# A change to a kernel

A Trainium2 kernel in raw Bass. Each change is traced through the code before it is run; then its result is given, and at the end why.

## The inputs

From the reference program:

~~~python
D_MODEL = 1024
BATCH = 1
SEQ = 512
DEPTH = 1
N_META = 16
CHUNK = 64
N_PAD = CHUNK - N_META
GLA_HEADS = 4
GLA_DK = 128
GLA_DV = 256
GLA_KEY = GLA_HEADS * GLA_DK
GLA_VAL = GLA_HEADS * GLA_DV
GATE_RANK = 16
GATE_TAU = 16.0
SSM_WIDTH = D_MODEL
SSM_GROUP = 16
SSM_GROUPS = SSM_WIDTH // SSM_GROUP
SSM_STATE = 64
D_FF = 4 * D_MODEL
EPS = 1e-6
Q_END = GLA_KEY
K_END = Q_END + GLA_KEY
V_END = K_END + GLA_VAL
R_END = V_END + GLA_VAL
A_END = R_END + GATE_RANK
U_END = A_END + SSM_WIDTH
G1_END = U_END + D_MODEL
IN_WIDTH = G1_END + D_MODEL
N_HEADS = 8
QK_NOPE_DIM = 64
QK_ROPE_DIM = 32
V_HEAD_DIM = 64
Q_LORA_RANK = 384
KV_LORA_RANK = 256
ROPE_BASE = 10000.0
Q_BLOCK = 128
QK_DIM = QK_NOPE_DIM + QK_ROPE_DIM
ATTN_WIDTH = N_HEADS * V_HEAD_DIM
CONV_CHANNELS = 512
CONV_KERNEL = 31
N_GROUPS = 4
EXPERTS_PER_GROUP = 8
TOP_K_IN_GROUP = 2
D_EXPERT = 128
IN_COLS = Q_LORA_RANK + KV_LORA_RANK + QK_ROPE_DIM + 2 * CONV_CHANNELS + 2 * D_MODEL
def setup_inputs(seed=0):
    out = dict(first_inputs(seed))
    for name, value in second_inputs(seed + 1).items():
        if name != "x":
            out[name + "_2"] = value
    return out
def setup_inputs(seed=0):
    import zlib
    import numpy as np
    out = dict(_drawn_inputs(seed))
    spreads = {}
    factors = {'a_re': 8.0,
     'b_re': 3.301,
     'b_im': 3.365,
     'c_re': 3.314,
     'c_im': 3.359,
     'b_glu': 4.515,
     'ada_b_2': 5.447,
     'norm1_g_2': 8.0,
     'norm2_g_2': 8.0,
     'q_norm_g_2': 8.0,
     'w_uq_2': 4.716,
     'kv_norm_g_2': 8.0,
     'conv_b_2': 8.0,
     'conv_ln_g_2': 8.0,
     'conv_ln_b_2': 8.0,
     'router_group_b_2': 8.0,
     'router_expert_b_2': 8.0,
     'final_norm_g_2': 2.754}
    for name, (base, spread) in spreads.items():
        noise = np.random.default_rng([zlib.crc32(name.encode()), seed]).standard_normal(out[name].shape)
        drawn = base * np.exp(spread * noise) if base else spread * noise
        out[name] = __import__('jax').numpy.asarray(drawn.astype(out[name].dtype))
    for name, factor in factors.items():
        out[name] = (out[name] * factor).astype(out[name].dtype)
    return out
~~~

## The kernel

This version passes the check below. Parts that the changes do not touch are left out, as marked.

~~~python
from contextlib import ExitStack
import math
import numpy as np
import concourse.bass as bass
from concourse import mybir
F32 = mybir.dt.float32
I32 = mybir.dt.int32
U32 = mybir.dt.uint32
F32R = mybir.dt.float32r
BF16 = mybir.dt.bfloat16
ALU = mybir.AluOpType
ACT = mybir.ActivationFunctionType
# ... lines 13 to 36 left out
PLAN = ([("k", i) for i in range(2)] + [("v", i) for i in range(4)] + [("q", i) for i in range(2)]
        + [("u", i) for i in range(4)] + [("r", i) for i in range(4)] + [("zg", i) for i in range(4)]
        + [("zs", 0), ("zs", 1)] + [("og", i) for i in range(4)])
for _j in range(4):
    PLAN += [("glua", _j), ("glub", _j)] + ([("zs", _j + 1)] if _j in (1, 2) else [])
PLAN += [("wo", i) for i in range(4)]
_a = 0
for _h in range(2):
    for _i in range(16):
        PLAN.append(("f1", 8 * _h + _i) if _i < 8 else ("f2", 8 * _h + _i - 8))
        if _i % 4 != 3:
            PLAN.append(("ada", _a))
            _a += 1
PLAN += [("cin", i) for i in range(4)] + [("lat", i) for i in range(3)]
PLAN += [("ga", i) for i in range(4)] + [("gc", i) for i in range(4)]
PLAN += [("uq", 0), ("uq", 1), ("kv", 0), ("oa", 0), ("oa", 1), ("oc", 0), ("oc", 1)] + [("wo2", i) for i in range(4)]
NU = len(PLAN)
# ... lines 54 to 66 left out
SPL = [n for n in range(NU) if PLAN[n][0] not in WHOLE]
ORDER = {n: k for k, n in enumerate(SPL)}
UNIT = {p: n for n, p in enumerate(PLAN)}
POOL_LOW = {UNIT[p] for p in [("zg", i) for i in range(4)] + [("zs", 0), ("zs", 1)] + [("cin", 3)]
# ... lines 71 to 88 left out
    def wait_ge(self, sem, value):
        if value > self.met.get(sem.name, 0):
            self.g.wait_ge(sem, value)
            self.met[sem.name] = value
# ... lines 93 to 100 left out
        before = self.tenant.get(i)
# ... lines 102 to 110 left out
    def at(self, *tile):
        return self.banks[self.place[tile]][:, :]
def program(nc, W, wmoe, mcst, vecs, cst, xT, wal, wgu, bc, rw, posr, posc, xslot, yslot, prep, bbar, ushuf, yshuf, out):
    ctx = ExitStack()
    with ctx:
# ... lines 116 to 141 left out
        def at(*name):
            if not counted:
                return values.get(name, (pe_done, 0))
            return values[name]
# ... lines 146 to 207 left out
        X, nrm, Z = tile("x", 4096, 8, 512), tile("norm_tmp", 8192, 4, 512), tile("z", 10240, 8, 512)
        rs, x2 = nrm[:, 3, :], tile("x_square", 36872, 512)
        rx, z4 = small[:, 16:20], small[:, 20:24]
# ... lines 211 to 240 left out
        OHL, OHT = nrm[:, 3, :].rearrange("p (m s) -> p m s", m=4), con("reset")[:, 0:512]
# ... lines 242 to 259 left out
        TK, TC = (slice(0, 256), slice(256, 512)), (slice(0, 2), slice(2, 4))
# ... lines 261 to 295 left out
        def tensor(g):
# ... lines 297 to 343 left out
            halves = [(n, xnh[:, :, lo:hi], xnl[:, :, lo:hi]) for n, (lo, hi) in enumerate(HALVES)]
# ... lines 345 to 347 left out
            for k in range(8):
                p.wait_ge(*at("sq", k))
                mm(ba, ones, sq[:, k % 4, 0:512], k == 0, k == 7)
                mm(bb[:, 0:16], ones, sq[:, k % 4, 512:NT], k == 0, k == 7).then_inc(*p.sig(("ms", 0), ("ms", 1), ("summed", k)))
# ... lines 352 to 355 left out
            for h, (lo, hi) in enumerate(HALVES):
                b = fresh("alow", h)[0:16, 0:hi - lo]
                p.wait_ge(*at("wal"))
                for k in range(8):
                    t = three(b, walh[:, k, :], wall[:, k, :], xnh[:, k, lo:hi], xnl[:, k, lo:hi], k == 0, k == 7)
                t.then_inc(*p.sig(("alow", h)))
                banks.close("alow", h)
            for half in range(2):
                for kg in range(2):
                    n = UNIT["v", 2 * half + kg]
                    wh, wl = weights(n, 4, 2048)
                    p.wait_ge(*at("low", n))
                    for m in range(5):
                        lo, hi = (16 + 128 * m, 144 + 128 * m) if m < 4 else (0, 16)
                        b = fresh("v", half, m) if kg == 0 else banks.at("v", half, m)
                        b = b if m < 4 else b[0:16, :]
                        for k in range(4):
                            t = three(b, xnh[:, 4 * kg + k, lo:hi], xnl[:, 4 * kg + k, lo:hi], wh[:, k, :], wl[:, k, :],
                                      kg == 0 and k == 0, kg == 1 and k == 3)
                        t.then_inc(*p.sig(("v", half, m), ("used", n)))
                        if kg:
                            banks.close("v", half, m)
                if half == 0:
                    p.wait_ge(*at("a_low"))
                    p.wait_ge(wgu_landed, 16)
                    for h in range(4):
                        for z, (lo, hi) in enumerate(HALVES):
                            b = fresh("gate", h, z)[:, 0:hi - lo]
                            mm(b, wgut[0:16, 128 * h:128 * h + 128], alow[0:16, lo:hi], True, True).then_inc(*p.sig(("gate", h, z)))
# ... lines 385 to 528 left out
            def sum_by_token(name, x, k=7, first=0):
                b = fresh(name) if k == first else banks.at(name)
                p.wait_ge(*at(name, "square", k))
                for m in range(4):
                    t = mm(b[:, m:m + 1], x[:, 128 * m:128 * m + 128], ones[:, 0:1], k == first and m == 0, k == 7)
                t.then_inc(*p.sig((name,), (name, "summed", k)))
# ... lines 535 to 543 left out
            def sum_half(name, z, x, first=True, last=True):
                b = fresh(name, z) if first else banks.at(name, z)
                for m in range(2):
                    t = mm(b[:, m:m + 1], x[:, 128 * m:128 * m + 128], ones[:, 0:1], first and m == 0, last)
                t.then_inc(*p.sig((name, z)))
                if last:
                    banks.close(name, z)
            def spread_half(name, z):
                b = fresh(name, "scale", z)
                p.wait_ge(*at("inverse", name, z))
                for m in range(2):
                    t = mm(b[:, 128 * m:128 * m + 128], rt4[:, 2 * z + m:2 * z + m + 1].to_broadcast([128, 128]), ident, True, True)
                t.then_inc(*p.sig((name, "scale", z)))
                banks.close(name, "scale", z)
            def in_halves(name, xh, xl, rows, beside):
                for z in range(2):
                    for i in range(2):
# ... lines 561 to 564 left out
                        for k in range(8):
                            p.wait_ge(*at(rows, k, z))
                            for j in range(2):
                                m = slice(128 * j, 128 * j + 128)
                                t = three(grown[j], wh[:, k, m], wl[:, k, m], xh[:, k, TK[z]], xl[:, k, TK[z]], k == 0, k == 7)
# ... lines 570 to 577 left out
            sum_by_token("mix_post", nrm[:, 2, :], first=7)
# ... lines 579 to 588 left out
            for hf in range(2):
                for i in range(16 - 2 * hf):
                    if i < 8:
                        n = 8 * hf + i
                        linear("f1", n, [(0, hh, hl)], each="h_split", after=column)
                        if (hf, i) == (1, 0):
                            b = fresh("ffn_pre")
                            p.wait_ge(*at("ffn_pre", "x_summed", 7))
                            for m in range(4):
                                t = mm(b[:, m:m + 1], x2[:, 128 * m:128 * m + 128], ones[:, 0:1], m == 0, m == 3)
                            t.then_inc(*p.sig(("ffn_pre",)))
                            banks.close("ffn_pre")
                        if (hf, i) == (1, 7):
                            p.end("end", "f1", "pe")
                    else:
                        c, kg = (i - 8) // 2, (i - 8) % 2
                        n = UNIT["f2", 8 * hf + i - 8]
                        wh, wl = weights(n, 8, 2048)
                        p.wait_ge(*at("low", n))
                        p.wait_ge(*at("f_split", 16 * hf + 8 * kg + 7))
                        for j in range(2):
                            b = fresh("f2", hf, 2 * c + j) if kg == 0 else banks.at("f2", hf, 2 * c + j)
                            for k in range(8):
                                t = three(b, wh[:, k, 128 * j:128 * j + 128], wl[:, k, 128 * j:128 * j + 128],
                                          fh[:, 8 * kg + k, :], fl[:, 8 * kg + k, :], kg == 0 and k == 0, kg == 1 and k == 7)
                                if k == 7:
                                    t.then_inc(*p.sig(("f2", hf, 2 * c + j), ("used", n), ("f_read", hf)))
                                if column:
                                    column(8 * j + k)
                            if kg:
                                banks.close("f2", hf, 2 * c + j)
                    n = UNIT["f1", 8 * hf + i] if i < 8 else UNIT["f2", 8 * hf + i - 8]
                    column = None
                    if PLAN[n + 1][0] == "ada" and PLAN[n + 1][1] % 8 == 7:
                        p.wait_ge(*at("ada_sum", PLAN[n + 1][1]))
                        column = modulation(PLAN[n + 1][1] // 8)
            def row_sum(k, z):
                p.wait_ge(*at("attn_pre", "square", k, z))
                sum_half("attn_pre", z, mt[:, k, TK[z]], k == 0, k == 7)
            for z in range(2):
                for kg in range(2):
                    n = UNIT["f2", 14 + kg]
                    wh, wl = weights(n, 8, 2048)
                    p.wait_ge(*at("low", n))
                    if (z, kg) == (1, 0):
                        p.wait_ge(*at("ada_sum", 23))
                        column = modulation(2)
                    for j in range(2):
                        b = fresh("f2", 1, 6 + j, z) if kg == 0 else banks.at("f2", 1, 6 + j, z)
                        for k in range(8):
                            t = three(b[:, 0:256], wh[:, k, 128 * j:128 * j + 128], wl[:, k, 128 * j:128 * j + 128],
                                      fh[:, 8 * kg + k, TK[z]], fl[:, 8 * kg + k, TK[z]], kg == 0 and k == 0, kg == 1 and k == 7)
                            if k == 7:
# ... lines 642 to 665 stand in the diff
                if (z, i, k) == (0, 1, 7):
                    row_sum(7, 1)
                    spread_half("attn_pre", 1)
            hb = [(0, hh2, hl2)]
            in_halves("cin", hh2, hl2, "h2_split", second_half)
            for i in range(2, 4):
                linear("cin", i, hb)
            for i in range(3):
                linear("lat", i, hb)
                if i == 0:
                    lent["conv"] = banks.take("conv")[1]
            linear("ga", 0, hb)
            sqs = [acc[:, 0, :], acc[:, 1, :], nrm[:, 0, :], nrm[:, 1, :], nrm[:, 2, :]]
            for name, lo, n in (("q_ms", 0, 3), ("kv_ms", 3, 2)):
                b = fresh(name)
                p.wait_ge(*at("lat_square", 4))
                for k in range(lo, lo + n):
                    t = mm(b, ones, sqs[k], k == lo, k == lo + n - 1)
                t.then_inc(*p.sig((name,)))
                banks.close(name)
            for i in range(1, 4):
                linear("ga", i, hb)
            for i in range(4):
                linear("gc", i, hb)
            p.end("end", "gates", "pe")
            for i in range(2):
                p.wait_ge(*at("lat_split", 2))
                linear("uq", i, [(0, qlh, qll)], 3, 1536)
            nkv = UNIT["kv", 0]
            wh, wl = weights(nkv, 2, 2048)
            p.wait_ge(*at("low", nkv))
            p.wait_ge(*at("lat_split", 4))
            for j in range(4):
                b = fresh("kh", j)
                for k in range(2):
                    t = three(b, wh[:, k, 128 * j:128 * j + 128], wl[:, k, 128 * j:128 * j + 128], kvh[:, k, :], kvl[:, k, :], k == 0, k == 1)
                t.then_inc(*p.sig(("kh", j)))
                banks.close("kh", j)
            p.end("end", "heads", "pe")
            def scores(h):
                p.wait_ge(*at("kh_ready"))
                p.wait_ge(*at("nope_ready"))
                p.wait_ge(*at("rope_ready"))
                p.wait_ge(*at("kpe_ready"))
                for m in range(4):
                    b = fresh("s", h, m)
                    mm(b, QH[0:96, h, 128 * m:128 * m + 128], KH[0:96, h, :], True, True).then_inc(*p.sig(("s", h, m), ("scored", h)))
# ... lines 713 to 748 left out
            for pr in range(4):
# ... lines 750 to 754 left out
                if pr == 1:
                    b = fresh("conv_var")
                    p.wait_ge(*at("conv_square"))
                    for c in range(4):
                        t = mm(b, ones, nrm[:, c, :], c == 0, c == 3)
# ... lines 760 to 784 left out
            sum_by_token("moe_pre", nrm[:, 2, :], first=7)
# ... lines 786 to 904 left out
        def scalar(g):
# ... lines 906 to 911 left out
            def next_high(name, i):
                k = ORDER[UNIT[name, i]] + 1
                if k < len(SPL):
                    high(SPL[k])
# ... lines 916 to 932 left out
            for k in range(8):
                a.wait_ge(x_landed[k // 2], 16)
                if k > 3:
                    a.wait_ge(*at("summed", k - 4))
# ... lines 937 to 970 left out
            for h in range(4):
                for z, (lo, hi) in enumerate(HALVES):
                    a.wait_ge(*at("gate", h, z))
                    g.activation(e1[:, h, lo:hi], banks.at("gate", h, z)[:, 0:hi - lo], ACT.Abs, bias=bg[:, h:h + 1]).then_inc(*a.sig(("gate_abs", h, z)))
# ... lines 975 to 1123 left out
            def mixed_high(lo):
                for k in range(lo, lo + 4):
# ... lines 1126 to 1172 left out
            def square(name, k, x):
                if k > 2:
                    a.wait_ge(*at(name, "summed", k - 3))
                g.activation(nrm[:, k % 3, :], x, ACT.Square).then_inc(*a.sig((name, "square", k)))
            def square_half(name, j, z, x):
                a.wait_ge(*(at(name, "added", j - 2, z) if (name, j) in (("mix_post", 6), ("mix_post", 7)) else at(name, "added", j - 2)))
                g.activation(nrm[:, j % 2, TK[z]], x, ACT.Square).then_inc(*a.sig((name, "to_add", j, z)))
            def square_to_add(name, j, x):
                if j > 2:
                    a.wait_ge(*at(name, "added", j - 2))
                g.activation(nrm[:, 2, :] if j == 0 else nrm[:, j % 2, :], x, ACT.Square).then_inc(*a.sig((name, "to_add", j)))
# ... lines 1184 to 1191 left out
            a.wait_ge(*at("end", "glu", "pe"))
            a.wait_ge(*at("end", "glu", "dve"))
            g.activation(cact, vec("c_2"), ACT.Sigmoid).then_inc(*a.sig(("c_sig",)))
            for i in range(4):
                next_high("wo", i)
                if i == 3:
                    root_table()
                for j in (2 * i, 2 * i + 1):
                    b = banks.at("wo", j, 0)
                    a.wait_ge(*at("wo", j, 0))
                    square_to_add("mix_post", j, b)
                    g.activation(Z[:, j, :], b, ACT.Copy).then_inc(*a.sig(("free", "wo", j, 0), ("wo_out", j)))
            root_by_token("mix_post")
            next_high("f1", 0)
            a.wait_ge(*at("end", "wo", "pe"))
            for k in range(8):
                a.wait_ge(*at("ffn_pre", "x", k))
                g.activation(hh[:, k, :], X[:, k, :], ACT.Identity, scale=vec("g_ffn_pre")[:, k:k + 1]).then_inc(*a.sig(("h_high", k)))
            for hf in range(2):
                for i in range(8):
                    if hf or i:
                        next_high("f1", 8 * hf + i)
                    for j in (2 * (8 * hf + i), 2 * (8 * hf + i) + 1):
                        z = j % 2
                        a.wait_ge(*at("relu", j))
                        if hf:
                            a.wait_ge(*at("f_read", 0))
                        g.activation(fh[:, j % 16, :], nrm[:, 2 * z, :], ACT.Square).then_inc(*a.sig(("f_high", j)))
                for i in range(8 - hf):
                    next_high("f2", 8 * hf + i)
                    if i % 2 == 0:
                        continue
                    for j in (i - 1, i):
                        if hf == 0:
                            if j == 0:
                                a.wait_ge(*at("ffn_pre", "x_summed", 7))
                            a.wait_ge(*at("f2", 0, j))
                            g.activation(Z[:, j, :], banks.at("f2", 0, j), ACT.Copy).then_inc(*a.sig(("free", "f2", 0, j), ("f2_half", j)))
                        else:
                            a.wait_ge(*at("f2_out", j))
                            square_to_add("ffn_post", j, Z[:, j, :])
                    if hf and i == 5:
                        root_table()
            def last_square(j, z):
                a.wait_ge(*at("f2_out", j, z))
                square_half("ffn_post", j, z, Z[:, j, TK[z]])
# ... lines 1238 to 1245 stand in the diff
            def h_high(k, z):
                a.wait_ge(*at("h2_value", k, z))
                g.activation(hh2[:, k, TK[z]], mt[:, k, TK[z]], ACT.Identity, bias=ada[0][:, k:k + 1]).then_inc(*a.sig(("h2_high", k, z)))
            def conv_rows(i, z):
                for j in (2 * i, 2 * i + 1):
                    a.wait_ge(*at("cin", j, z))
                    g.activation(CA[:, j, TK[z]], banks.at("cin", j, z)[:, 0:256], ACT.Copy).then_inc(*a.sig(("free", "cin", j, z), ("cin_out", j)))
# ... lines 1253 to 1268 stand in the diff
            root_half("attn_pre", 1)
            for k in range(8):
                h_high(k, 1)
            conv_rows(1, 0)
            next_high("cin", 1)
            conv_rows(0, 1)
            conv_rows(1, 1)
            next_high("cin", 2)
            def conv_gate(i):
                for j in (2 * i, 2 * i + 1):
                    a.wait_ge(*at("cin", j, 0))
                    a.wait_ge(*at("conv_zero"))
                    g.activation(CU[:, j - 4, 30:542], banks.at("cin", j, 0), ACT.Sigmoid).then_inc(*a.sig(("free", "cin", j, 0), ("cin_out", j)))
            a.wait_ge(*at("angles"))
            g.activation(TR[:, 1, :], TR[:, 2, :], ACT.Sin).then_inc(*a.sig(("sin",)))
            g.activation(TR[:, 0, :], TR[:, 2, :], ACT.Abs).then_inc(*a.sig(("cos_abs",)))
            a.wait_ge(*at("cos_angle"))
            g.activation(TR[:, 0, :], TR[:, 0, :], ACT.Sin).then_inc(*a.sig(("cos",)))
            conv_gate(2)
            next_high("cin", 3)
            conv_gate(3)
            for i in range(3):
                next_high("lat", i)
                for j in (2 * i, 2 * i + 1):
                    if j < 5:
                        a.wait_ge(*at("lat", j, 0))
                        g.activation(LAT[:, j, :], banks.at("lat", j, 0), ACT.Copy).then_inc(*a.sig(("free", "lat", j, 0), ("lat_out", j)))
            sqs = [acc[:, 0, :], acc[:, 1, :], nrm[:, 0, :], nrm[:, 1, :], nrm[:, 2, :]]
            for k in range(5):
                a.wait_ge(*at("lat_out", k))
                g.activation(sqs[k], LAT[:, k, :], ACT.Square).then_inc(*a.sig(("lat_square", k)))
            next_high("ga", 0)
            sigmoids("ga", 0, lambda j: GA[:, j, :])
            next_high("ga", 1)
            root(("q_ms",), rs, 384, 512)
            next_high("ga", 2)
            sigmoids("ga", 1, lambda j: GA[:, j, :])
            for name, lo, n, h in (("q_ms", 0, 3, qlh), ("kv_ms", 3, 2, kvh)):
                if lo:
                    next_high("ga", 3)
                    a.wait_ge(*at("lat_value", 2))
                    root((name,), rs, 256, 512)
                    sigmoids("ga", 2, lambda j: GA[:, j, :])
                for k in range(n):
                    a.wait_ge(*at("lat_value", lo + k))
                    g.activation(h[:, k, :], LAT[:, lo + k, :], ACT.Copy).then_inc(*a.sig(("lat_high", lo + k)))
            sigmoids("ga", 3, lambda j: GA[:, j, :])
# ... lines 1316 to 1351 left out
            for h in range(8):
# ... lines 1353 to 1358 left out
                if h == 1:
                    for c in range(4):
                        a.wait_ge(*at("conv_centred", c))
                        g.activation(nrm[:, c, :], CO[:, c, :], ACT.Square).then_inc(*a.sig(("conv_square",)))
# ... lines 1363 to 1369 left out
            for c in range(4):
# ... lines 1371 to 1373 left out
                g.activation(nrm[:, c % 3, :], CO[:, c, :], ACT.Sigmoid).then_inc(*a.sig(("conv_sig", c)))
# ... lines 1375 to 1487 left out
        def low(t, g, n):
            t.wait_ge(*at("high", n))
            hi = wst[:, side(n), 0, :].bitcast(F32)
            g.tensor_tensor(wst[:, side(n), 1, :], ringt[:, n % RING, :], hi, SUB).then_inc(*t.sig(("low", n), ("released", n)))
        def vector(g):
            v = Tally(g, dve_done, values)
            def next_low(name, i):
                k = ORDER[UNIT[name, i]] + 1
                if k < len(SPL) and SPL[k] not in POOL_LOW:
                    low(v, g, SPL[k])
# ... lines 1498 to 1518 left out
            def alow_out():
                for h, (lo, hi) in enumerate(HALVES):
                    v.wait_ge(*at("alow", h))
                    g.tensor_copy(alow[0:16, lo:hi], banks.at("alow", h)[0:16, 0:hi - lo]).then_inc(*v.sig(("free", "alow", h), ("a_low",)))
# ... lines 1523 to 1596 left out
            next_low("k", 0)
# ... lines 1598 to 1616 left out
            next_low("k", 1)
# ... lines 1618 to 1622 left out
            next_low("v", 0)
            for cb in range(4):
                turns(cb)
            next_low("v", 1)
# ... lines 1627 to 1629 left out
            for h in range(4):
                for z, (lo, hi) in enumerate(HALVES):
                    v.wait_ge(*at("gate_abs", h, z))
                    g.tensor_scalar(LA[:, h, lo:hi], banks.at("gate", h, z)[:, 0:hi - lo], bg[:, h:h + 1], 0.0, ADD, ALU.min).then_inc(
                        *v.sig(("free", "gate", h, z)))
            next_low("v", 2)
# ... lines 1636 to 1640 left out
            next_low("v", 3)
# ... lines 1642 to 1679 left out
            next_low("q", 0)
            weights_out(3)
            next_low("q", 1)
# ... lines 1683 to 1720 left out
            next_low("u", 0)
            weights_out(5)
            for h in range(4):
# ... lines 1724 to 1732 left out
                if h < 3:
                    next_low("u", h + 1)
                else:
                    next_low("r", 0)
# ... lines 1737 to 1845 left out
            for cb in range(8):
# ... lines 1847 to 1852 left out
                if cb in (0, 2):
                    next_low("r", 1 + cb // 2)
# ... lines 1855 to 1871 left out
            next_low("zs", 1)
            for i in range(4):
                next_low("og", i)
# ... lines 1875 to 1879 left out
            for i in range(4):
                next_low("glua", i)
# ... lines 1882 to 1886 left out
                next_low("glub", i)
# ... lines 1888 to 1896 left out
                if i in (1, 2):
                    next_low("zs", i + 1)
            v.end("end", "glu", "dve")
            def sums(name, j):
                if j:
                    v.wait_ge(*at(name, "to_add", j))
                    g.tensor_tensor(nrm[:, 2, :], nrm[:, 2, :], nrm[:, j % 2, :], ADD).then_inc(*v.sig((name, "added", j), (name, "square", j)))
                    v.wait_ge(*v.own())
            def sums_half(name, j, z):
                if j:
                    v.wait_ge(*at(name, "to_add", j, z))
                    g.tensor_tensor(nrm[:, 2, TK[z]], nrm[:, 2, TK[z]], nrm[:, j % 2, TK[z]], ADD).then_inc(
                        *v.sig((name, "added", j, z), (name, "square", 7, z)))
                    v.wait_ge(*v.own())
            def inverse_half(name, z, times=None):
                v.wait_ge(*at("root", name, z))
                g.reciprocal(rt4[:, TC[z]], rt4[:, TC[z]]).then_inc(*v.sig(*([] if times is not None else [("inverse", name, z)])))
                if times is not None:
                    v.wait_ge(*v.own())
                    g.tensor_tensor(rt4[:, TC[z]], rt4[:, TC[z]], times[:, TC[z]], MUL).then_inc(*v.sig(("inverse", name, z)))
            def residual_half(name, after, z, gain, then=None, beside=None):
                scale = banks.at(after, "scale", z)[:, 0:256]
                v.wait_ge(*at(after, "scale", z))
                for k in range(10):
                    if k < 8:
# ... lines 1922 to 1926 left out
                        g.scalar_tensor_tensor(out=Z[:, k, TK[z]], in0=Z[:, k, TK[z]], scalar=gain[:, k:k + 1], in1=scale, op0=MUL, op1=MUL).then_inc(
                            *v.sig((name, "z", k, z), ("free", after, "scale", z)))
                        if k % 2 == 0:
                            v.wait_ge(*v.own())
                            g.tensor_tensor(X[:, k, TK[z]], X[:, k, TK[z]], Z[:, k, TK[z]], ADD).then_inc(*v.sig((name, "x", k, z)))
# ... lines 1932 to 1950 left out
                        v.wait_ge(res_landed[1], 16)
                    if k < 8:
                        if name == "ffn_pre":
                            v.wait_ge(*at("wo_out", k))
                        g.scalar_tensor_tensor(out=Z[:, k, :], in0=Z[:, k, :], scalar=gain[:, k:k + 1], in1=scale, op0=MUL, op1=MUL).then_inc(
                            *v.sig((name, "z", k), ("free", after, "scale")))
                        if k % 2 == 0:
                            v.wait_ge(*v.own())
                            g.tensor_tensor(X[:, k, :], X[:, k, :], Z[:, k, :], ADD).then_inc(*v.sig((name, "x", k)))
                    if then and k > 1:
                        then(k - 2)
            def split_h(k):
                if k == 0:
                    v.wait_ge(*at("end", "wo", "pe"))
                v.wait_ge(*at("h_high", k))
                g.scalar_tensor_tensor(out=hl[:, k, :], in0=X[:, k, :], scalar=vec("g_ffn_pre")[:, k:k + 1], in1=hh[:, k, :].bitcast(F32),
                                       op0=MUL, op1=SUB).then_inc(*v.sig(("h_split", k)))
            for i in range(4):
                next_low("wo", i)
                for j in (2 * i, 2 * i + 1):
                    sums("mix_post", j)
            residual("ffn_pre", "mix_post", vec("g_mix_post"), split_h)
            v.wait_ge(*at("c_sig"))
            g.tensor_tensor(cact, cact, vec("c_2"), MUL).then_inc(*v.sig())
            v.wait_ge(*v.own())
            def ada_begin(n):
                q, k = PLAN[n][1] // 8, PLAN[n][1] % 8
                u = ringt[:, n % RING, :]
                v.wait_ge(*landed(n))
                if k == 0:
                    if q:
                        v.wait_ge(*at("ada", q - 1))
                    g.tensor_scalar(adab, u, cact[:, 0:1], None, MUL).then_inc(*v.sig(("released", n)))
                else:
                    v.wait_ge(*at("ada_sum", PLAN[n][1] - 1))
                    g.scalar_tensor_tensor(out=adab, in0=u, scalar=cact[:, k:k + 1], in1=adab, op0=MUL, op1=ADD).then_inc(*v.sig(("released", n)))
                v.end("ada_sum", PLAN[n][1])
            def ada_end(n):
                q = PLAN[n][1] // 8
                v.wait_ge(*at("ada", q))
                g.tensor_tensor(adat[:, 16 * q:16 * q + 16], banks.at("ada", q)[:, 0:16], vec("ada_b_2")[:, 16 * q:16 * q + 16], ADD).then_inc(
                    *v.sig(("free", "ada", q), ("modulation", q)))
            summed = None
            for hf in range(2):
                for i in range(16):
                    n = UNIT["f1", 8 * hf + i] if i < 8 else UNIT["f2", 8 * hf + i - 8]
# ... lines 1997 to 2002 stand in the diff
                        break
                    if hf or i:
                        next_low(*PLAN[n])
                    if i < 8:
                        for j in (2 * (8 * hf + i), 2 * (8 * hf + i) + 1):
                            r, s = nrm[:, 2 * (j % 2), :], nrm[:, 2 * (j % 2) + 1, :]
                            v.wait_ge(*at("f1", j, 0))
                            g.tensor_scalar(r, banks.at("f1", j, 0), 0.0, None, MAX).then_inc(
                                *v.sig(("free", "f1", j, 0), ("relu", j)))
                            v.wait_ge(*v.own())
                            g.tensor_tensor(s, r, r, MUL).then_inc(*v.sig())
                            v.wait_ge(*v.own())
                            v.wait_ge(*at("f_high", j))
                            g.tensor_tensor(fl[:, j % 16, :], s, fh[:, j % 16, :].bitcast(F32), SUB).then_inc(*v.sig(("f_split", j)))
                        if (hf, i) == (1, 1):
                            v.wait_ge(*at("ffn_pre"))
                            g.tensor_scalar(rx, banks.at("ffn_pre")[:, 0:4], 1.0 / 1024, eps, MUL, ADD).then_inc(*v.sig(("free", "ffn_pre")))
                            v.wait_ge(*v.own())
                            g.reciprocal(rx, rx).then_inc(*v.sig())
                    elif i % 2 and hf and i < 15:
                        for j in (i - 9, i - 8):
                            v.wait_ge(*at("f2", 1, j))
                            v.wait_ge(*at("f2_half", j))
                            g.tensor_tensor(Z[:, j, :], Z[:, j, :], banks.at("f2", 1, j), ADD).then_inc(*v.sig(("free", "f2", 1, j), ("f2_out", j)))
                            sums("ffn_post", j)
                    if summed:
                        ada_end(summed)
                        if beside:
                            ada_begin(n + 1)
                    summed = n + 1 if beside and PLAN[n + 1][1] % 8 == 7 else None
            def last_row(j, z):
                v.wait_ge(*at("f2", 1, j, z))
                v.wait_ge(*at("f2_half", j))
                g.tensor_tensor(Z[:, j, TK[z]], Z[:, j, TK[z]], banks.at("f2", 1, j, z)[:, 0:256], ADD).then_inc(
                    *v.sig(("free", "f2", 1, j, z), ("f2_out", j, z)))
            def z_squares(z):
                v.wait_ge(*at("ffn_post", z))
                g.tensor_tensor(z4[:, TC[z]], banks.at("ffn_post", z)[:, 0:2], rx[:, TC[z]], MUL).then_inc(*v.sig(("free", "ffn_post", z)))
                v.wait_ge(*v.own())
                g.tensor_tensor(z4[:, TC[z]], z4[:, TC[z]], rx[:, TC[z]], MUL).then_inc(*v.sig(("z_square", z)))
            def h_value(k, z):
                v.wait_ge(*at("attn_pre", "x", k, z))
                g.scalar_tensor_tensor(out=mt[:, k, TK[z]], in0=X[:, k, TK[z]], scalar=g1[:, k:k + 1], in1=banks.at("attn_pre", "scale", z)[:, 0:256],
                                       op0=MUL, op1=MUL).then_inc(*v.sig(("h2_value", k, z), ("free", "attn_pre", "scale", z)))
            def h_split(k, z):
                v.wait_ge(*at("h2_high", k, z))
                g.scalar_tensor_tensor(out=hl2[:, k, TK[z]], in0=mt[:, k, TK[z]], scalar=ada[0][:, k:k + 1], in1=hh2[:, k, TK[z]].bitcast(F32),
# ... lines 2050 to 2062 stand in the diff
            sums_half("ffn_post", 7, 0)
            z_squares(0)
# ... lines 2065 to 2072 stand in the diff
                v.wait_ge(*v.own())
# ... lines 2074 to 2088 stand in the diff
            h_rows(1)
            next_low("cin", 1)
            v.wait_ge(pos_landed, 32)
            g.tensor_copy(pos_f, pint.bitcast(I32)).then_inc(*v.sig())
            def convolve(c):
                cw = vec("conv_w_2").rearrange("p (c k) -> p c k", k=31)
                v.wait_ge(*at("conv_input", c))
                grown = banks.at("conv")
                if c == 0:
                    v.wait_ge(*at("free", *lent["conv"]))
                for k in range(31):
                    i = CU[:, c, k:k + 512]
                    if k == 0:
                        v.wait_ge(*v.own())
                        g.tensor_scalar(grown, i, cw[:, c, 0:1], vec("conv_b_2")[:, c:c + 1], MUL, ADD).then_inc(*v.sig())
                    else:
                        v.wait_ge(*v.own())
                        o = CO[:, c, :] if k == 30 else grown
                        g.scalar_tensor_tensor(out=o, in0=i, scalar=cw[:, c, k:k + 1], in1=grown, op0=MUL, op1=ADD).then_inc(
                            *v.sig(("convolved",), ("free", "conv")))
            def conv_product(j):
                v.wait_ge(*at("cin_out", j))
                o = CU[:, j - 4, 30:542]
                g.tensor_tensor(o, o, CA[:, j - 4, :], MUL).then_inc(*v.sig(("conv_input", j - 4)))
            def rope(o, b, free):
                v.wait_ge(*v.own())
                g.tensor_tensor(KP[64:96, 0, :], b[64:96, :], TR[64:96, 0, :], MUL).then_inc(*v.sig())
                g.tensor_tensor(KP[64:96, 1, :], b[96:128, :], TR[96:128, 1, :], MUL).then_inc(*v.sig(free))
                v.wait_ge(*v.own())
                g.tensor_tensor(o, KP[64:96, 0, :], KP[64:96, 1, :], ADD).then_inc(*v.sig(("rope_ready",)))
            v.wait_ge(*v.own())
            PR = TR[:, 2, :]
            g.tensor_scalar(PR, pos_f[:, 0:512], con("freq"), None, MUL).then_inc(*v.sig())
            v.wait_ge(*v.own())
            reduce_angle(PR, PR, TR[:, 0, :])
            g.tensor_scalar(PR, PR, PI_IN, -PI_IN, ALU.min, MAX).then_inc(*v.sig(("angles",)))
            v.wait_ge(*at("cos_abs"))
            g.tensor_scalar(TR[:, 0, :], TR[:, 0, :], -1.0, math.pi / 2, MUL, ADD).then_inc(*v.sig(("cos_angle",)))
            v.wait_ge(*at("sin"))
            g.tensor_scalar(TR[:, 1, :], TR[:, 1, :], con("sign"), None, MUL).then_inc(*v.sig(("signed",)))
            for m in range(4):
                g.tensor_scalar(MK[:, m, :], pos_f[:, 0:512], pos_f[:, 512 + m:513 + m], BIG, ALU.is_gt, MUL).then_inc(*v.sig(("pos_read",)))
            conv_product(4)
            conv_product(5)
            convolve(0)
            conv_product(6)
            conv_product(7)
# ... lines 2136 to 2140 left out
            for name, lo, n, dim, h, l, gain in (("q_ms", 0, 3, 384, qlh, qll, "q_norm_g_2"), ("kv_ms", 3, 2, 256, kvh, kvl, "kv_norm_g_2")):
                inverse(rs, "root", name)
                v.wait_ge(*v.own())
                for k in range(n + 1):
                    if k < n:
                        v.wait_ge(*at("lat_out", lo + k))
                        g.scalar_tensor_tensor(out=LAT[:, lo + k, :], in0=LAT[:, lo + k, :], scalar=vec(gain)[:, k:k + 1], in1=rs,
                                               op0=MUL, op1=MUL).then_inc(*v.sig(("lat_value", lo + k)))
                    if k:
                        v.wait_ge(*at("lat_high", lo + k - 1))
                        g.tensor_tensor(l[:, k - 1, :], LAT[:, lo + k - 1, :], h[:, k - 1, :].bitcast(F32), SUB).then_inc(*v.sig(("lat_split", lo + k - 1)))
# ... lines 2152 to 2155 left out
            for i in range(2):
                next_low("uq", i)
# ... lines 2158 to 2165 left out
            next_low("kv", 0)
# ... lines 2167 to 2195 left out
            for pr in range(4):
# ... lines 2197 to 2207 left out
                if pr == 1:
                    next_low("oa", 0)
# ... lines 2210 to 2226 left out
            next_low("oa", 1)
            oa_out(1)
            for i in range(2):
                next_low("oc", i)
# ... lines 2231 to 2238 left out
            for i in range(4):
                if i < 3:
                    next_low("wo2", i)
# ... lines 2242 to 2442 left out
        def gpsimd(g):
            q = Tally(g, pool_done, values)
            def next_low(name, i):
                k = ORDER[UNIT[name, i]] + 1
                if k < len(SPL) and SPL[k] in POOL_LOW:
                    q.wait_ge(*q.own())
                    low(q, g, SPL[k])
# ... lines 2450 to 2495 left out
            next_low("r", 3)
            gate_r(3)
            for i in range(4):
                next_low("zg", i)
            next_low("zs", 0)
# ... lines 2501 to 2505 left out
            def residual_half(name, z):
                for k in (1, 3, 5, 7):
                    q.wait_ge(*at(name, "z", k, z))
                    q.wait_ge(*q.own())
                    g.tensor_tensor(X[:, k, TK[z]], X[:, k, TK[z]], Z[:, k, TK[z]], ADD).then_inc(*q.sig((name, "x", k, z)))
# ... lines 2511 to 2519 left out
            residual_half("attn_pre", 0)
            residual_half("attn_pre", 1)
# ... lines 2522 to 2524 left out
            for name, n in (("cin", 4), ("lat", 3), ("ga", 4), ("gc", 4)):
                for i in range(n):
                    next_low(name, i)
            q.wait_ge(*at("end", "gates", "pe"))
            next_low("uq", 0)
# ... lines 2530 to 2532 left out
            next_low("uq", 1)
            for c in range(4):
                q.wait_ge(*at("conv_sig", c))
                q.wait_ge(*q.own())
                g.tensor_tensor(CO[:, c, :], CO[:, c, :], nrm[:, c % 3, :], MUL).then_inc(*q.sig(("conv_silu", c)))
# ... lines 2538 to 2565 left out
        def sync(g):
# ... lines 2567 to 2571 left out
            def loads(lo, hi):
                for n in range(lo, min(hi, NU)):
# ... lines 2574 to 2628 left out
            loads(UNIT["wo", 0] + RING + 1, UNIT["cin", 0] + RING + 1)
# ... lines 2630 to 2633 left out
            loads(UNIT["cin", 0] + RING + 1, NU)
# ... lines 2635 to 2695 left out
def layout(a):
# ... lines 2697 to 2701 left out
    parts = {
        "u": lay(w[:, 3088:4112][:, turned], 256), "k": lay(w[:, 512:1024], 256), "q": lay(w[:, 0:512], 256),
        "v": np.stack([w[512 * kg:512 * kg + 512, 1024 + 512 * hf:1536 + 512 * hf].reshape(4, 128, 512)
                       .transpose(1, 0, 2).reshape(128, 2048) for hf in range(2) for kg in range(2)]),
# ... lines 2706 to 2717 left out
    parts["cin"] = lay(w[:, 672:1696], 256)
# ... lines 2719 to 2730 left out
    W = np.stack([parts[n][i] for n, i in PLAN])
# ... lines 2732 to 2768 left out
~~~

## The check

Each version is built for the chip and then run in the instruction-level simulator with its race detector on. The run must end, and the outputs must be finite and agree with the reference within bounds. A version can fail by a data race, a semaphore race, a deadlock, NaN or inf, wrong values, a read of memory that it has not written, or a refusal by the build. The simulator fills memory that was never written with NaN and refuses most reads of bytes that still belong to an earlier tile.

## Change 1, to the kernel above

~~~diff
--- before.py
+++ after.py
@@ -642,24 +642,26 @@
                                 t.then_inc(*p.sig(("f2", 1, 6 + j, z), ("used", n), ("f_read", 1)))
                             if (z, kg) == (1, 0):
                                 column(8 * j + k)
-                            if (z, kg, j) == (1, 1, 1) and k in (3, 5, 7):
-                                row_sum(k // 2 - 1, 0)
+                            if (z, kg, j, k) == (1, 0, 0, 3):
+                                p.wait_ge(*at("ffn_post", "square", 7, 0))
+                                sum_half("ffn_post", 0, nrm[:, 2, TK[0]])
+                            if (z, kg, j) == (1, 1, 0) and k > 1:
+                                row_sum(k - 2, 0)
+                            if (z, kg, j, k) == (1, 1, 1, 1):
+                                row_sum(6, 0)
+                                row_sum(7, 0)
+                            if (z, kg, j, k) == (1, 1, 1, 5):
+                                spread_half("attn_pre", 0)
                         if kg:
                             banks.close("f2", 1, 6 + j, z)
                         if (z, kg, j) == (1, 0, 0):
-                            p.wait_ge(*at("ffn_post", "square", 7, 0))
-                            sum_half("ffn_post", 0, nrm[:, 2, TK[0]])
-                        if (z, kg, j) == (1, 0, 1):
                             spread_half("ffn_post", 0)
             p.end("end", "ffn", "pe")
-            for k in range(3, 8):
-                row_sum(k, 0)
-            spread_half("attn_pre", 0)
             def second_half(z, i, k):
-                if (z, i, k) == (0, 0, 3):
+                if (z, i, k) == (0, 0, 4):
                     p.wait_ge(*at("ffn_post", "square", 7, 1))
                     sum_half("ffn_post", 1, nrm[:, 2, TK[1]])
-                if (z, i, k) == (0, 0, 6):
+                if (z, i, k) == (0, 0, 7):
                     spread_half("ffn_post", 1)
                 if (z, i) == (0, 1) and k:
                     row_sum(k - 1, 1)
@@ -1238,8 +1240,8 @@
             def z_root(z):
                 a.wait_ge(*at("z_square", z))
                 g.activation(rt4[:, TC[z]], z4[:, TC[z]], ACT.Sqrt, scale=1.0 / 1024, bias=eps).then_inc(*a.sig(("root", "ffn_post", z)))
-            def x_squares(z):
-                for k in range(8):
+            def x_squares(z, lo=0, hi=8):
+                for k in range(lo, hi):
                     a.wait_ge(*at("attn_pre", "x", k, z))
                     a.wait_ge(*at("end", "f1", "pe"))
                     g.activation(mt[:, k, TK[z]], X[:, k, TK[z]], ACT.Square).then_inc(*a.sig(("attn_pre", "square", k, z)))
@@ -1253,16 +1255,19 @@
             last_square(6, 0)
             last_square(7, 0)
             z_root(0)
+            x_squares(0, 0, 6)
             next_high("f2", 15)
-            x_squares(0)
-            last_square(6, 1)
+            x_squares(0, 6, 8)
             root_half("attn_pre", 0)
-            next_high("cin", 0)
             for k in range(8):
                 h_high(k, 0)
                 if k == 0:
+                    last_square(6, 1)
+                if k == 1:
+                    next_high("cin", 0)
+                if k == 3:
                     last_square(7, 1)
-                if k == 4:
+                if k == 6:
                     z_root(1)
             x_squares(1)
             conv_rows(0, 0)
@@ -1997,6 +2002,11 @@
                     beside = PLAN[n + 1][0] == "ada"
                     if (hf, i) == (0, 0):
                         next_low(*PLAN[n])
+                    if (hf, i) == (1, 14):
+                        next_low(*PLAN[n])
+                        ada_begin(n + 1)
+                        summed = None
+                        continue
                     if beside and not summed:
                         ada_begin(n + 1)
                     if (hf, i) == (1, 15):
@@ -2050,13 +2060,12 @@
                                        op0=ADD, op1=SUB).then_inc(*v.sig(("h2_split", k, z), ("h2_split", k)))
             def h_rows(z, beside=None):
                 v.wait_ge(*at("attn_pre", "scale", z))
-                for k in range(9):
-                    if k < 8:
-                        h_value(k, z)
-                    if k:
-                        h_split(k - 1, z)
+                for k in range(8):
+                    h_value(k, z)
                     if beside:
                         beside(k)
+                    for j in ((), (0,), (1,), (), (2,), (3,), (4,), (5, 6, 7))[k]:
+                        h_split(j, z)
             last_row(6, 0)
             sums_half("ffn_post", 6, 0)
             last_row(7, 0)
@@ -2065,8 +2074,6 @@
             inverse_half("ffn_post", 0, rx)
             residual_half("attn_pre", "ffn_post", 0, vec("g_ffn_post"))
             ada_end(UNIT["ada", 23])
-            last_row(6, 1)
-            sums_half("ffn_post", 6, 1)
             v.wait_ge(*v.own())
             for gs, name, sc in ((g1, "norm1_g_2", ada[1]), (g2, "norm2_g_2", ada[4])):
                 g.tensor_scalar(gs, sc, 1.0, None, ADD).then_inc(*v.sig())
@@ -2074,15 +2081,18 @@
                 g.tensor_tensor(gs, gs, vec(name), MUL).then_inc(*v.sig())
             next_low("f2", 15)
             inverse_half("attn_pre", 0)
-            last_row(7, 1)
             def between(k):
+                if k == 0:
+                    last_row(6, 1)
                 if k == 1:
+                    sums_half("ffn_post", 6, 1)
+                if k == 3:
+                    last_row(7, 1)
+                if k == 4:
                     sums_half("ffn_post", 7, 1)
-                if k == 4:
-                    z_squares(1)
-                if k == 6:
-                    inverse_half("ffn_post", 1, rx)
             h_rows(0, between)
+            z_squares(1)
+            inverse_half("ffn_post", 1, rx)
             next_low("cin", 0)
             residual_half("attn_pre", "ffn_post", 1, vec("g_ffn_post"))
             inverse_half("attn_pre", 1)
~~~

### Trace

1. The hunks in order.
 - PE, last f2 unit: `sum_half("ffn_post", 0, ...)` moves into (1,0,0,3) and `spread_half("ffn_post", 0)` to the end of (1,0,0). `row_sum(0..7, 0)` and `spread_half("attn_pre", 0)` move into the (1,1) pass. The `second_half` hooks move from k 3 and 6 to k 4 and 7. PSUM banks touched: ffn_post, attn_pre and their scales.
 - ACT: `x_squares` gains `lo, hi`.
 - ACT body: `x_squares(0, 0, 6)` goes ahead of `next_high("f2", 15)`. `last_square(6, 1)` goes after `h_high(0)`, `next_high("cin", 0)` after `h_high(1)`, `last_square(7, 1)` after `h_high(3)`, `z_root(1)` after `h_high(6)`.
 - DVE unit loop: a special case at (1,14) runs `next_low`, then `ada_begin`, then `continue`.
 - DVE `h_rows`: eight trips, with splits taken from a tuple.
 - DVE tail: `last_row(6,1)`, `sums_half(6,1)` and `last_row(7,1)` go into `between`, where `sums_half(7,1)` moves from k 1 to k 4. `z_squares(1)` and `inverse_half("ffn_post", 1, rx)` go after `h_rows(0, between)`.

2. PE row sums. In pass (1,1,0), k = 2..7 gives `row_sum(k - 2, 0)` for rows 0..5; (1,1,1,1) gives rows 6 and 7. All eight rows appear once, first with `k == 0` and last with `k == 7`. The scale comes after them, at (1,1,1,5). Count correct.

3. Can the PE reach (1,1,0) while ACT waits on it? ACT runs `z_root(0)`, then `x_squares(0, 0, 6)`, whose rows need X from `residual_half("attn_pre", "ffn_post", 0, ...)`. That needs the ffn_post scale, issued at the end of (1,0,0). Next, `next_high("f2", 15)` prepares the split unit after f2 15, which is cin 0; its buffer-side rule is in left-out lines, and if it waits on f2 14, that is read last at (1,0,1,7), which precedes (1,1). Rows 6 and 7 are squared after that, and the PE waits for them only at (1,1,1,1). No cycle here.

4. ffn_post half 0. The PE waits `at("ffn_post", "square", 7, 0)`, produced by DVE `sums_half("ffn_post", 7, 0)`, fed by ACT `last_square(7, 0)`. Both precede on their engines and need only the z = 0 outputs of f2. The inverse needs `z_squares(0)`, then `z_root(0)`, then the DVE reciprocal, in that order. Closed.

5. DVE at (1,14): n is f2 14 and PLAN[n+1] is ada 23, as i = 14 has 14 % 4 = 2. The old path called `ada_begin` and `next_low` as well; only their order flips. `next_low` here waits on the high part of f2 15, which ACT emits at `next_high("f2", 14)` in its hf = 1 loop (i = 6). The PE asks for `ada_sum` 23 only at (z, kg) = (1, 0), after both f2 units have been used for z = 0. The old `summed` value was dropped at the break, and `ada_end(UNIT["ada", 23])` stands later. Closed.

6. Bank reuse: `spread_half("attn_pre", 0)` now takes a bank while the tenant f2 (1,6,1) is freed by `last_row(6, 1)`, which runs after `h_value(0, 0)` and so after that scale. If `fresh` handed out that bank, the PE would wait on itself. The choice of bank is in left-out lines, so this stays open and carries no weight.

7. Now `h_rows(0, between)` against ACT, trip by trip. The tuple `((), (0,), (1,), (), (2,), (3,), (4,), (5, 6, 7))[k]` gives the splits.
 - k = 0: `h_value(0)`, `last_row(6, 1)`, no split. ACT: `h_high(0)`, then `last_square(6, 1)`, served by `last_row(6, 1)`.
 - k = 1: `h_value(1)`, `sums_half(6, 1)` served by `last_square(6, 1)`, split 0 served by `h_high(0)`.
 - k = 2: `h_value(2)`, split 1 served by `h_high(1)`. ACT then does the cin 1 high part, whose buffer was last used by the PE at (1,1,1,7) if sides alternate; the PE has no DVE wait after the scale there. No blockage is visible.
 - k = 3: `h_value(3)`, `last_row(7, 1)`. ACT: `h_high(2)`, `h_high(3)`, `last_square(7, 1)`, all served.
 - k = 4: `h_value(4)`, `sums_half(7, 1)` served by `last_square(7, 1)`, split 2.
 - k = 5 and 6: values 5 and 6, splits 3 and 4, served by `h_high(3)` and `h_high(4)`.
 - k = 7: `h_value(7)`, then splits 5, 6 and 7. Splits 5 and 6 need `h_high(5)` and `h_high(6)`, which ACT reaches.

8. Does split 7 get its producer? `h_split(7, 0)` begins `v.wait_ge(*at("h2_high", 7, 0))`. That mark comes only from `h_high(7, 0)` on ACT. ACT's order is `h_high(6, 0)`, then `if k == 6: z_root(1)`, then `h_high(7, 0)`. `z_root(1)` begins `a.wait_ge(*at("z_square", 1))`.

9. Who gives ("z_square", 1)? Only DVE `z_squares(1)`, in its second `tensor_tensor`. It no longer sits in `between` (formerly `if k == 4`); it is now the line after `h_rows(0, between)`. DVE must therefore finish split 7 before it can issue `z_squares(1)`.
 The cycle is: DVE stands at `h2_high` (7, 0), ACT stands at `z_square` 1 ahead of `h_high(7, 0)`, and `z_square` 1 lies behind the DVE wait.

10. Could either wait be skipped or met early? `wait_ge` drops a wait only if `met` already holds that value. The `z_square` mark is issued on the DVE after `h_value(7, 0)` and all splits of z = 0, while the latest DVE mark ACT has awaited is `h_value(6, 0)`, an earlier one. The count cannot be there already. Likewise `h2_high` (7, 0) is a later ACT mark than `h_high(6, 0)`. The Trainium skill, in its PSUM page, states that ScalarE and VectorE queues are strict FIFO, so neither engine can step past its wait. The old code had no such loop: `z_root(1)` came after `h_high(4)`, and `z_squares(1)` ran inside trip 4, ahead of split 7.

11. Remaining places. `second_half` at (0,0,4) waits for the `square` 7 mark of half 1, given in trip 4, so the PE passes it and gives the ffn_post sum; that does not help, as the DVE has not reached `z_squares(1)`. New operands keep the shapes and engines of the old ones. `h_value` overwrites `mt` only after the attn_pre scale, which follows every row sum that reads the squares.

12. Weighing: the bank question of step 6 is undecided and not needed. The cycle of steps 8 to 10 is met on every schedule: ACT at `z_root(1)`, DVE at `h_split(7, 0)`. No race or unwritten read was found ahead of it. The forecast is that the kernel stops for ever in the first half of the h2 rows.

Verdict before the run: it deadlocks (chance of passing: 3 in 100).

### Result

The version deadlocked.

~~~text
DeadlockException: Deadlock detected!
simulate(): machine quiescent with 43 timeline(s) still parked — deadlock:
  core 0 I-11700: parked on SemWait { wait: SyncWait { sync_type: semaphore, id: 101, ant_name: Some("act_done"), wait_mode: sem_ge_imm, wait_value: Some(506), wait_reg: None }, receive_overhead_ns: 7 }
  core 0 I-13191: parked on SemWait { wait: SyncWait { sync_type: semaphore, id: 102, ant_name: Some("dve_done"), wait_mode: sem_ge_imm, wait_value: Some(872), wait_reg: None }, receive_overhead_ns: 8 }
  core 0 I-13899: parked on SemWait { wait: SyncWait { sync_type: semaphore, id: 102, ant_name: Some("dve_done"), wait_mode: sem_ge_imm, wait_value: Some(898), wait_reg: None }, receive_overhead_ns: 0 }
  core 0 I-5230: parked on SemWait { wait: SyncWait { sync_type: semaphore, id: 102, ant_name: Some("dve_done"), wait_mode: sem_ge_imm, wait_value: Some(864), wait_reg: None }, receive_overhead_ns: 29 }
[cut]
~~~

## Trying a fix

Steps 8 to 10 found it. `act_done` 506 is likely the DVE at `h2_high` (7, 0), `dve_done` 864 the PE at split 7, 872 Pool at row 1, 898 split (7, 1); ACT's line is cut. A repair must issue `h_high(7, 0)` before `z_root(1)`, keeping the DVE order.

~~~diff
--- before.py
+++ after.py
@@ -1268,5 +1268,5 @@
                 if k == 3:
                     last_square(7, 1)
-                if k == 6:
+                if k == 7:
                     z_root(1)
             x_squares(1)
~~~

With `z_root(1)` after `h_high(7, 0)`, the DVE gets its last split, issues `z_squares(1)`, and ACT's root then serves `inverse_half`. The PE's scale at (0, 0, 7) follows. The root still precedes `x_squares(1)`, and no operand changes. If 864 is split 7, the bank of step 6 did not block. Left to fear are a later bank wait in left-out lines and a race beyond the point reached; both seem less likely than a pass. Chance of passing: 85 in 100.

The patched version passed the check.

The pass confirms the cure. The cycle is gone for good, and no order is added beyond one place in ACT's queue: the change's `z_root(1)` ahead of `h_high(7, 0)` is given up. With the DVE order changed instead, `z_squares(1)` behind split 4 and ahead of split 7 would also break the cycle. Ahead of split 4 it would wait for the PE's sum at (0, 0, 4), which appears to follow the PE's own wait for split 4; the call of that hook is in left-out lines. Which engine each number belongs to is inferred, as some lines are left out; the distances from 864 to 872 and to 898 agree with a count of the DVE's marks in the printed lines. The patched version was not run on a chip.

## Why change 1 failed

The rule that decides is program order: an engine that stands at a wait issues nothing behind it, so two engines that each wait for a mark which lies behind the other's wait stand for ever. It comes from the order of the lines, with the queues that the Trainium skill's PSUM page calls strict FIFO. Before the change, `z_squares(1)` in trip 4 preceded split 7, so ACT's root never held up `h_high(7, 0)` for good. A chip would therefore hang too; not run.

The trace in hindsight. The forecast was right, by the true cause; steps 8 to 10 decided it and hold. In step 7, "which ACT reaches" speaks of splits 5 and 6, and holds. One statement of step 1 is false. It says that `row_sum(0..7, 0)` moves into the (1,1) pass, but rows 0 to 2 were already there, at (1,1,1) with k = 3, 5 and 7; only rows 3 to 7 come in from outside. The forecast does not rest on it. Step 6, the choice of bank for `spread_half("attn_pre", 0)`, rested on left-out lines, as did the buffer-side rule in steps 3 and 7. The patched version keeps those placements and passes, which settles these doubts for the simulator.

To carry over. When a step is moved past the end of a loop on one engine, find the other engine's wait for it and check that nothing the loop itself still needs is issued behind that wait.
